# A change to a kernel

A Trainium2 kernel in raw Bass. Each change is traced through the code before it is run; then its result is given, and at the end why.

## The inputs

From the reference program:

~~~python
D_MODEL = 2048
BATCH = 1
SEQ = 256
DEPTH = 1
DEC_BATCH = 8
DEC_SEQ = 4
PAST_LEN = 256
PAGE_SIZE = 128
HEAD_DIM = 128
N_HEADS_TOTAL = D_MODEL // HEAD_DIM
N_HEADS_B = N_HEADS_TOTAL // 2
N_GROUPS_A = N_HEADS_TOTAL - N_HEADS_B
W_B = N_HEADS_B * HEAD_DIM
W_A = N_GROUPS_A * HEAD_DIM
D_MIX = W_A + W_B
CHUNK = 128
MOBA_BLOCK = 256
MOBA_TOPK = 3
MOBA_GATHER_ROWS = 64
NUM_BUCKETS = 32
MAX_DISTANCE = 1024
CONV_W = 3
D_FF = ((8 * D_MODEL // 3 + 127) // 128) * 128
ALPHA = (2 * DEPTH) ** 0.25
BETA = (8 * DEPTH) ** -0.25
LN_EPS = 1e-5
NEG_INF = -1e30
kernel_name = 'hymba_gmlp_moba_convffn_decoder_step'
_drawn_inputs = setup_inputs
def setup_inputs(seed: int = 0) -> dict:
    key = jax.random.key(seed)
    ks = jax.random.split(key, 32)
    f32 = jnp.float32
    n_pages = PAST_LEN // PAGE_SIZE
    n_used = DEC_BATCH * n_pages
    n_phys = n_used + max(1, n_used // 4)
    def nrm(k, shape, s):
        return jax.random.normal(k, shape, f32) * s
    page_table = jax.random.permutation(ks[0], n_phys)[:n_used].reshape(DEC_BATCH, n_pages).astype(jnp.int32)
    return {
        'x_prompt': nrm(ks[1], (BATCH, SEQ, D_MODEL), 1.0),
        'x_sample': nrm(ks[2], (DEC_BATCH, DEC_SEQ, D_MODEL), 1.0),
        'cache_k': nrm(ks[3], (DEPTH, n_phys, PAGE_SIZE, N_HEADS_B, HEAD_DIM), 1.0),
        'cache_v': nrm(ks[4], (DEPTH, n_phys, PAGE_SIZE, N_HEADS_B, HEAD_DIM), 1.0),
        'state_ffn_conv': nrm(ks[5], (DEPTH, DEC_BATCH, CONV_W - 1, 2 * D_FF), 1.0),
        'page_table': page_table,
        'c_prompt': nrm(ks[6], (BATCH, D_MODEL), 1.0),
        'c_sample': nrm(ks[7], (DEC_BATCH, D_MODEL), 1.0),
        'w_ada': nrm(ks[8], (DEPTH, D_MODEL, 6 * D_MODEL), 0.5 * D_MODEL ** -0.5),
        'b_ada': nrm(ks[9], (DEPTH, 6 * D_MODEL), 0.02),
        'w_in': nrm(ks[10], (DEPTH, D_MODEL, 3 * W_B + 2 * W_A), D_MODEL ** -0.5),
        'ln_sgu_g': 1.0 + nrm(ks[11], (DEPTH, W_A), 0.1),
        'ln_sgu_b': nrm(ks[12], (DEPTH, W_A), 0.02),
        'w_s': nrm(ks[13], (DEPTH, N_GROUPS_A, CHUNK, CHUNK), CHUNK ** -0.5),
        'b_s': 1.0 + nrm(ks[14], (DEPTH, N_GROUPS_A, CHUNK), 0.1),
        'rel_bias': nrm(ks[15], (NUM_BUCKETS, N_HEADS_B), 0.5),
        'norm_a_g': 1.0 + nrm(ks[16], (DEPTH, W_A), 0.1),
        'norm_b_g': 1.0 + nrm(ks[17], (DEPTH, W_B), 0.1),
        'w_out': nrm(ks[18], (DEPTH, D_MIX, D_MODEL), BETA * D_MIX ** -0.5),
        'ln1_g': 1.0 + nrm(ks[19], (DEPTH, D_MODEL), 0.1),
        'ln1_b': nrm(ks[20], (DEPTH, D_MODEL), 0.02),
        'w_up': nrm(ks[21], (DEPTH, D_MODEL, 2 * D_FF), D_MODEL ** -0.5),
        'w_conv': nrm(ks[22], (DEPTH, CONV_W, 2 * D_FF), CONV_W ** -0.5),
        'b_conv': nrm(ks[23], (DEPTH, 2 * D_FF), 0.02),
        'w_down': nrm(ks[24], (DEPTH, D_FF, D_MODEL), BETA * D_FF ** -0.5),
        'ln2_g': 1.0 + nrm(ks[25], (DEPTH, D_MODEL), 0.1),
        'ln2_b': nrm(ks[26], (DEPTH, D_MODEL), 0.02),
    }
def setup_inputs(seed=0):
    import zlib
    import numpy as np
    out = dict(_drawn_inputs(seed))
    spreads = {}
    factors = {'ln_sgu_b': 2.905,
     'b_s': 6.115,
     'norm_a_g': 5.522,
     'norm_b_g': 5.584,
     'ln1_b': 2.878,
     'b_conv': 8.0,
     'ln2_b': 2.907}
    for name, (base, spread) in spreads.items():
        noise = np.random.default_rng([zlib.crc32(name.encode()), seed]).standard_normal(out[name].shape)
        drawn = base * np.exp(spread * noise) if base else spread * noise
        out[name] = __import__('jax').numpy.asarray(drawn.astype(out[name].dtype))
    for name, factor in factors.items():
        out[name] = (out[name] * factor).astype(out[name].dtype)
    return out
~~~

## The kernel

This version passes the check below. Parts that the changes do not touch are left out, as marked.

~~~python
import math
from contextlib import ExitStack
import concourse.bass as bass
import numpy as np
from concourse import mybir
F32 = mybir.dt.float32
F32R = mybir.dt.float32r
I32 = mybir.dt.int32
ALU = mybir.AluOpType
ACT = mybir.ActivationFunctionType
AX = mybir.AxisListType
P = 128
D = 2048
SEQ = 256
NSEQ, TOK = 8, 4
SAMP = NSEQ * TOK
ROWS = SEQ + SAMP
HEADS = 8
PAST = 256
PAGES = 2
FF = 5504
KT = D // P
FT = FF // P
BUCKETS, MAXDIST = 32, 1024
ALPHA = 2.0 ** 0.25
# ... lines 26 to 29 left out
CW = UW - 2
TABLES = 1 + 4 * TOK
OUT_BANKS = (2, 3)
MODS = 9
SLAB = 2 * 4 * P
RING = 4
AHEAD = 3
# ... lines 37 to 46 left out
S_OUT = S_IN + IN_N
S_UP = [S_OUT + 32, S_OUT + 128, S_OUT + 224]
# ... lines 49 to 57 left out
ADA_STEPS = 16
A_UP = 160
A_LATE = 116
G1, SH2, SC2, G2 = 32, 48, 64, 80
HALF = 8
ADA_RING, BURST = 8, 4
MOD_UNITS = [(0, HALF, 0, 16), (8, HALF, 2, 18), (16, 16, 4, 20), (32, 16, 8, 24), (48, 16, G1, G1 + 4), (64, 16, 12, 28),
# ... lines 65 to 67 left out
U_LAST_IN, U_SC2, U_SH2B, U_SC2B = 7, 8, 9, 10
Q_UP = 11
# ... lines 70 to 80 left out
V_ADA, V_G1, V_B1, V_NA, V_NB, V_G2, V_B2, V_CONV = 0, 96, 112, 128, 136, 144, 160, 176
V_SG = V_CONV + 4 * 2 * FT
V_SB = V_SG + HEADS
V_ALL = V_SB + HEADS
# ... lines 85 to 112 left out
        self.eng, self.sem, self.n, self.it, self.per, self.start = eng, sem, 0, None, 0, 0
    def link(self, ins):
        self.n += 1
        ins.then_inc(self.sem, 1)
        self.eng.wait_ge(self.sem, self.n if self.it is None else self.it * self.per + self.n)
    def enter(self, it, per):
        self.it, self.per, self.start = it, per, self.n
    def leave(self, iterations):
        assert self.n - self.start == self.per, (self.n - self.start, self.per)
        self.n += self.per * (iterations - 1)
        self.it = None
def decoder_layer_program(nc, io, n_phys):
    with ExitStack() as ctx:
# ... lines 126 to 128 left out
        def place(name, shape, dt=F32, over=None):
            nonlocal top
            size = (4 * int(np.prod(shape[1:])) + 31) // 32 * 32
            offset = top if over is None else over
            if over is None:
                top += size
            assert offset + size <= SBUF_BYTES - 32, (name, offset + size)
            return nc.alloc_sbuf_tensor_at(name, shape, dt, offset=base + offset), offset
        T = KT * ROWS
        xT, _ = place("xT", [P, T])
        hH, o_h = place("hH", [P, T], F32R)
        hL, o_hl = place("hL", [P, T], F32R)
        modT, _ = place("modT", [P, 96 * MODS])
        vec, _ = place("vec", [P, V_ALL])
        cst, _ = place("cst", [P, C_ALL])
        ones, _ = place("ones", [P, P])
        cT, _ = place("cT", [P, KT * 32])
        raw, _ = place("raw", [P, RING * SLAB])
        wH, _ = place("wH", [P, RING * SLAB], F32R)
        wL, _ = place("wL", [P, RING * SLAB], F32R)
        ada, _ = place("ada", [P, RING * 1024])
        adaS, _ = place("adaS", [P, 512])
        past, o_past = place("past", [P, 2 * FT * 16])
        wsT, o_ws = place("wsT", [P, HEADS * P])
        bd, o_bd = place("bd", [SAMP, HEADS * SAMP])
        small, _ = place("small", [P, 160])
# ... lines 155 to 161 stand in the diff
        Vrm, o_v = place("Vrm", [P, 2 * 1024])
        Vn, o_vn = place("Vn", [P, 1024])
        VAs, o_vas = place("VAs", [SAMP, 1024])
        mix, _ = place("mix", [P, 32 * ROWS], F32R, over=o_proj)
        adaX, _ = place("adaX", [P, 2 * 1024], over=o_h + 4 * H_SLOTS * ROWS)
        adaY, _ = place("adaY", [P, 2 * 1024], over=o_hl + 4 * H_SLOTS * ROWS)
        H32, _ = place("H32", [P, 4 * ROWS], over=o_v)
        hot, _ = place("hot", [BUCKETS + 1, REL_N], over=o_vn)
        rbias, _ = place("rbias", [BUCKETS + 1, HEADS], over=o_vn + 1568)
        bvec, _ = place("bvec", [HEADS, 2 * REL_N], over=o_vn + 1632)
        RRb, _ = place("RRb", [P, ROWS], over=o_vas)
        RRa, _ = place("RRa", [P, ROWS], over=o_va + 6144 + 1536)
        VA0, _ = place("VA0", [P, 1024], over=o_h)
        VA1, _ = place("VA1", [P, 1024], over=o_hl)
        Lp, _ = place("Lp", [P, 2 * 384], over=o_va)
        Pp, _ = place("Pp", [P, 2 * 384], over=o_va + 3072)
        PTp, _ = place("PTp", [P, 2 * 384], over=o_va + 6144)
        BS, _ = place("BS", [P, 1024], over=o_vn)
        SG, _ = place("SG", [SAMP, 1024], over=o_s4)
        SH, _ = place("SH", [SAMP, 1024], over=o_past)
        SBi, _ = place("SBi", [P, 2 * ROWS], over=o_h)
        E4, _ = place("E4", [P, 2 * TOK], over=o_h + 2304)
        Qm, _ = place("Qm", [P, 2 * 256], over=o_h + 2336)
        Ls, _ = place("Ls", [P, 2 * ROWS], over=o_h + 4608)
        PTs, _ = place("PTs", [P, 4 * P], over=o_h + 6912)
        TB, _ = place("TB", [P, HEADS * 256], over=o_h + 9216)
        PN, _ = place("PN", [SAMP, 2 * P], over=o_h + 17408)
        KV0, _ = place("KV0", [P, 2048], over=o_hl + 9216)
        KV1, _ = place("KV1", [P, 2048], over=o_hl)
        PTm, _ = place("PTm", [P, 2 * 512], over=o_ws)
        OS, _ = place("OS", [P, 2 * P], over=o_bd)
        top = region
        ffH, _ = place("ffH", [P, 16 * ROWS], F32R)
        ffL, _ = place("ffL", [P, 16 * ROWS], F32R)
        U, _ = place("U", [P, 4 * UW])
        CV, o_cv = place("CV", [P, 4 * CW])
# ... lines 198 to 204 stand in the diff
        ident = cst[:, C_ID:C_ID + P]
        KV = (KV0, KV1)
        def sem(name):
            return ctx.enter_context(nc.semaphore(name))
        raw_in = [sem(f"raw_in{i}") for i in range(RING)]
        ada_in = [sem(f"ada_in{i}") for i in range(ADA_RING)]
        hi_done = sem("hi_done")
        split_done = sem("split_done")
# ... lines 213 to 215 left out
        bank_full = [sem(f"bank_full{i}") for i in range(8)]
# ... lines 217 to 223 left out
        gelu_ready, ws_ready = sem("gelu_ready"), sem("ws_ready")
        bvec_stored = sem("bvec_stored")
        sgu_in, table_in = sem("sgu_in"), sem("table_in")
        var_ready, va_sd, va_rs, va_ready, gm_ready = sem("var_ready"), sem("va_sd"), sem("va_rs"), sem("va_ready"), sem("gm_ready")
        vas_done = sem("vas_done")
        logit_ready, exp_ready, prob_ready = sem("logit_ready"), sem("exp_ready"), sem("prob_ready")
        kv_in, kv_used = [sem("kv_in0"), sem("kv_in1")], sem("kv_used")
        qm_ready, ptm_ready, pages_in, tails_stored = sem("qm_ready"), sem("ptm_ready"), sem("pages_in"), sem("tails_stored")
# ... lines 232 to 242 stand in the diff
        k_stored, v_stored, va_stored, stored = sem("k_stored"), sem("v_stored"), sem("va_stored"), sem("stored")
        taken, done = [1] * 5 + [0] * 3, [0] * 8
        JOBS = {}
        def take(pe, job, bank, it=0, per=0):
            if taken[bank]:
                pe.wait_ge(bank_free[bank], taken[bank] + it * per)
            JOBS[job] = (bank, done[bank], taken[bank], per)
            taken[bank] += 1
            return ps[:, bank, :]
        def fill(ins, job):
            done[JOBS[job][0]] += 1
            ins.then_inc(bank_full[JOBS[job][0]], 1)
        def filled(eng, job, it=0):
            bank, n, _, per = JOBS[job]
            eng.wait_ge(bank_full[bank], n + 1 + it * per)
            return ps[:, bank, :]
        def release(ins, job):
            ins.then_inc(bank_free[JOBS[job][0]], 1)
        def released(eng, job, it=0):
            bank, _, n, per = JOBS[job]
            eng.wait_ge(bank_free[bank], n + 1 + it * per)
        def tile(t, k, lo=0, hi=ROWS):
            return t[:, k * ROWS + lo:k * ROWS + hi]
        def tiles(t, k, n, lo=0, hi=ROWS):
            if isinstance(k, int):
                v = t[:, k * ROWS:(k + n) * ROWS]
            else:
                v = t[:, bass.ds(k * ROWS, n * ROWS)]
            return v.rearrange("p (k c) -> p k c", k=n)[:, :, lo:hi]
        def spread(ap, *dims):
            return bass.AP(ap.tensor, ap.offset, [list(ap.ap[0])] + [list(d) for d in dims])
        def mods(k, n):
            if isinstance(k, int):
                v = modT[:, k * MODS:(k + n) * MODS]
            else:
                v = modT[:, bass.ds(k * MODS, n * MODS)]
            return (spread(v, [MODS, n], [0, SEQ]),
                    spread(v.rearrange("p (k c) -> p k c", k=n)[:, :, 1:MODS], [MODS, n], [1, NSEQ], [0, TOK]))
        def by_seq(v, n):
            return v.rearrange("p k (n t) -> p k n t", t=TOK)
# ... lines 283 to 288 left out
        def mix_lo(k):
            return tile(mix, 24 + k if k < 8 else k - 8)
        def mixed(k):
# ... lines 292 to 297 stand in the diff
        block = ctx.enter_context(nc.Block())
        @block.tensor
        def _(pe):
            def products(s, i, rhs_hi, rhs_lo, banks, first, last, ktiles=2, taking=None):
                pe.wait_ge(split_done, s + 1)
                n = len(banks)
                for t in range(n):
                    for kk in range(ktiles):
# ... lines 306 to 312 left out
                        mm = nc.tensor.matmul(out, wH[:, w:w + P], rhs_hi(kk), start=False, stop=stop)
# ... lines 314 to 337 left out
            def ada_next(a):
                q = max(u for u in range(len(MOD_UNITS)) if MOD_UNITS[u][0] <= a)
                first, n, _, _ = MOD_UNITS[q]
                step = ada_half_slab if n == HALF else ada_slab
                if a == MOD_UNITS[2][0]:
                    released(pe, "bias")
                if a == MOD_UNITS[U_SC2][0]:
                    released(pe, "s PN")
                step(a % ADA_RING, ada_turn_of(a), a - first, max(q - 1, 0) if q < U_SC2 else q, ada_bank(q))
# ... lines 347 to 352 left out
            def ada_turn(copies, job, it=0, per=0, blocks=2, bank=7):
                pe.wait_ge(adaS_ready, copies + 1)
                b = take(pe, job, bank, it, per)
                for j in range(blocks):
                    mm = nc.tensor.transpose(b[:, j * P:(j + 1) * P], adaS[:, j * P:(j + 1) * P], ident)
                fill(mm, job)
# ... lines 359 to 413 left out
                    fill(nc.tensor.matmul(b[0:HEADS, 0:REL_N], rbias[:, :], hot[:, :], start=True, stop=True), "bias")
# ... lines 415 to 549 left out
            for h in range(HEADS):
                hh, hq = divmod(h, 4)
                mm = nc.tensor.matmul(ps[32 * hq:32 * hq + 32, hh, 0:P], PN[0:SAMP, hh * P + 32 * hq:hh * P + 32 * hq + 32],
# ... lines 553 to 565 left out
            def turn_rows(g, ln):
                pe.wait_ge(s4_ready, 4 * ln + g + 1)
                for r, bank in enumerate((4, 5, 7)):
                    n = P if r < 2 else SAMP
                    b = take(pe, ("rows", ln, g, r), bank)
# ... lines 571 to 585 stand in the diff
                        pe.wait_ge(m_split, 17)
                    products(S_OUT + 16 + 4 * g + j, j, lambda kk: mix_hi(8 + 2 * j + kk), lambda kk: mix_lo(8 + 2 * j + kk),
                             range(4), j == 0, j == 3, taking=lambda t: take(pe, ("out", g, t), t))
# ... lines 589 to 591 left out
            a = MOD_UNITS[U_SC2B][0]
            for k in range(4):
                ada_next(a + k)
# ... lines 595 to 611 stand in the diff
            def after_loop(banks, per, iterations):
                for bank in banks:
# ... lines 614 to 626 stand in the diff
                else:
                    with pe.Fori(0, UP_GROUPS[ph]) as g:
                        up_group(g * 8 + S_UP[ph], 0, ("up", ph), g, 1)
# ... lines 630 to 639 left out
                else:
                    for g in range(4):
                        for j in range(6):
                            if g == 0:
                                pe.wait_ge(ff_ready, GROUPS_BEFORE[2] + j + 1)
                            products(S_DN[2] + 6 * g + j, 6 * g + j, lambda kk: tile(ffH, 2 * j + kk),
                                     lambda kk: tile(ffL, 2 * j + kk), range(4), j == 0, j == 5, ktiles=2 if j < 5 else 1,
                                     taking=lambda t: take(pe, ("down", 2, g, t), t))
# ... lines 648 to 654 stand in the diff
                if not isinstance(s, int) or s >= RING:
                    sp.wait_ge(split_done, s - RING + 1)
                src = source[bass.ds(index, 1), :, :].rearrange("a p c -> (a p) c") if not isinstance(index, int) else source[index, :, :]
                sp.dma_start(raw[:, slot * SLAB:slot * SLAB + cols], src).then_inc(raw_in[slot], 16)
            def load_ada(a, slot):
                if not isinstance(a, int) or a >= A_UP:
                    sp.wait_ge(ada_used, a - RING + 1)
# ... lines 662 to 705 left out
            for g in range(4):
                for j in range(6):
                    s = S_DN[2] + 6 * g + j
                    if j < 5:
# ... lines 710 to 715 stand in the diff
                return small[:, 140 + i:141 + i]
            def hi(s, n4, slot, cols=SLAB):
                act.wait_ge(raw_in[slot], n4 * 16 + 16)
                if not isinstance(s, int) or s >= RING:
                    act.wait_ge(used, s - RING + 1)
                o = slot * SLAB
                nc.scalar.activation(wH[:, o:o + cols], raw[:, o:o + cols], ACT.Copy).then_inc(hi_done, 1)
            def hi_ahead(s0, n0, i):
                j = i + AHEAD
                hi(s0 + j, n0 + j // RING, j % RING)
# ... lines 726 to 879 left out
            for i in range(IN_N + 1):
# ... lines 881 to 891 left out
                if i == 7:
                    act.dma_start(xT[:, 4 * ROWS:], io["xT"][:, 4 * ROWS:]).then_inc(x_rest_in, 16)
# ... lines 894 to 898 left out
            attention()
            def out_rest():
# ... lines 901 to 946 stand in the diff
                act.wait_ge(tails_ready, G + 1)
                act.wait_ge(pads_set, 1)
                for n, t in enumerate(banks):
# ... lines 950 to 957 left out
            def up_silu(G, gg, halves=2):
# ... lines 959 to 961 left out
                act.wait_ge(ff32_ready, G + 1)
                nc.scalar.activation(tiles(ffH, gg * 2, halves), tiles(Ff, 0, halves), ACT.Copy).then_inc(ffH_ready, 1)
# ... lines 964 to 978 stand in the diff
                else:
                    s1, count, G1st, job = s0, UP_GROUPS[ph], G0, ("up", ph)
                with act.Fori(0, count) as g:
# ... lines 982 to 999 left out
                else:
                    for g in range(4):
                        for j in range(6):
                            q = 6 * g + j
# ... lines 1004 to 1017 stand in the diff
            vec_tt, vec_ts, vec_stt = nc.vector.tensor_tensor, nc.vector.tensor_scalar, nc.vector.scalar_tensor_tensor
            def lo(s, slot, cols=SLAB):
                dve.wait_ge(hi_done, s + 1)
                o = slot * SLAB
                vec_tt(wL[:, o:o + cols], raw[:, o:o + cols], wH[:, o:o + cols].bitcast(F32), ALU.subtract).then_inc(split_done, 1)
            def mod_finish(job, bases, it=0, gate=False, n=4):
                def entries(t, base_tile, w, at=0):
                    if isinstance(base_tile, int):
                        return t[:, at + base_tile * w:at + (base_tile + n) * w]
                    return t[:, bass.ds(base_tile * w + at, n * w)]
                b = filled(dve, job, it)
                for q, base_tile in enumerate(bases):
                    if n == 2:
                        ins = vec_tt(spread(entries(modT, base_tile, MODS), [MODS, 2], [1, MODS]), spread(b[:, 64 * q:64 * q + 1], [32, 2], [1, MODS]),
                                     spread(entries(vec, base_tile, 1, V_ADA), [1, 2], [0, MODS]), ALU.add)
                    else:
                        ins = vec_tt(spread(entries(modT, base_tile, MODS), [2 * MODS, 2], [MODS, 2], [1, MODS]),
                                     spread(b[:, 64 * q:64 * q + 1], [32, 2], [P, 2], [1, MODS]),
                                     spread(entries(vec, base_tile, 1, V_ADA), [2, 2], [1, 2], [0, MODS]), ALU.add)
                release(ins, job)
                released(dve, job, it)
                if gate:
                    for base_tile in bases:
                        v = entries(modT, base_tile, MODS)
                        ins = vec_ts(v, v, 1.0 / ALPHA, None, ALU.mult)
                    steps.link(ins)
# ... lines 1044 to 1186 left out
                    release(nc.vector.tensor_copy(bvec[:, REL_N:2 * REL_N], b[0:HEADS, 0:REL_N]), "bias")
# ... lines 1188 to 1337 left out
            vec_tt(m, m, spread(vec[:, V_NB:V_NB + 1], [1, 8], [0, SAMP]), ALU.mult).then_inc(m_ready, 1)
            dve.wait_ge(mH_ready, 17)
            vec_tt(tiles(mix, 0, 8, SEQ, ROWS), m, tiles(mix, 8, 8, SEQ, ROWS).bitcast(F32), ALU.subtract).then_inc(m_split, 1)
# ... lines 1341 to 1347 stand in the diff
                    vec_tt(by_seq(tiles(S4, t, 1, SEQ, ROWS), 1), by_seq(ps[:, t:t + 1, SEQ:ROWS], 1), mods(n, 1)[1], ALU.mult)
                    ins = vec_stt(tile(S4, t, 0, SEQ), ps[:, t, 0:SEQ], modT[:, n * MODS:n * MODS + 1], tile(xT, 4 * g + t, 0, SEQ),
                                  ALU.mult, ALU.add)
                    release(ins, job(t))
                released(dve, job(3))
                vec_tt(tiles(S4, 0, 4, SEQ, ROWS), tiles(S4, 0, 4, SEQ, ROWS), tiles(xT, 4 * g, 4, SEQ, ROWS), ALU.add).then_inc(s4_ready, 1)
# ... lines 1354 to 1387 stand in the diff
                if q in (U_SC2, U_SC2B):
                    released(dve, ("turn", q))
                    fold_norm(q == U_SC2B)
            for g in range(4):
                for j in range(1, 5):
# ... lines 1393 to 1417 stand in the diff
                    both = [2 * pair, 2 * pair + 1][:halves]
                    for t in both:
                        released(dve, (job, t), it)
                    cv, u = lambda t: CV[:, t * CW:(t + 1) * CW], lambda t, d: U[:, t * UW + d:t * UW + d + CW]
                    for t in both:
                        ins = vec_ts(cv(t), u(t, 0), cw[:, 4 * t:4 * t + 1], cw[:, 4 * t + 3:4 * t + 4], ALU.mult, ALU.add)
                    steps.link(ins)
                    for t in both:
                        ins = vec_stt(cv(t), u(t, 1), cw[:, 4 * t + 1:4 * t + 2], cv(t), ALU.mult, ALU.add)
                    steps.link(ins)
                    for t in both:
                        ins = vec_stt(cv(t), u(t, 2), cw[:, 4 * t + 2:4 * t + 3], cv(t), ALU.mult, ALU.add)
                    ins.then_inc(conv_ready, 1)
            def gated(G, gg, halves):
# ... lines 1432 to 1434 left out
                rows = lambda x: spread(x[:, :, SEQ + 2:SEQ + 3], [CW, halves], [TOK + 2, NSEQ], [1, TOK])
                vec_tt(tiles(Ff, 0, halves, 0, SEQ), a[:, :, 0:SEQ], v[:, :, 0:SEQ], ALU.mult)
                vec_tt(by_seq(tiles(Ff, 0, halves, SEQ, ROWS), halves), rows(a), rows(v), ALU.mult).then_inc(ff32_ready, 1)
                dve.wait_ge(ffH_ready, G + 1)
                vec_tt(tiles(ffL, gg * 2, halves), tiles(Ff, 0, halves), tiles(ffH, gg * 2, halves).bitcast(F32),
                       ALU.subtract).then_inc(ff_ready, 1)
            def accumulate(g, ph, td, s_last):
                S4d = tiles(S4, 0, 4, SEQ, ROWS)
# ... lines 1443 to 1449 stand in the diff
                    vec_tt(by_seq(S4d[:, t:t + 1, :], 1), by_seq(ps[:, t:t + 1, SEQ:ROWS], 1), gates, ALU.mult)
                    if t == 0:
                        dve.wait_ge(dve_step, g + steps.n)
                    x = xT[:, bass.ds(g * (4 * ROWS) + t * ROWS, SEQ)]
                    release(vec_stt(x, ps[:, t, 0:SEQ], small[:, 148 + t:149 + t], x, ALU.mult, ALU.add), ("down", ph, t))
                released(dve, ("down", ph, 3), g)
                x = tiles(xT, g * 4, 4, SEQ, ROWS)
                vec_tt(x, x, S4d, ALU.add)
# ... lines 1458 to 1473 stand in the diff
                for count, s1, G1st, job in loops:
                    with dve.Fori(0, count) as g:
                        steps.enter(g, 4)
# ... lines 1477 to 1499 left out
                else:
                    for g in range(4):
                        for j in range(6):
                            q = 6 * g + j
                            s = S_DN[2] + q + AHEAD
                            if j == 5:
# ... lines 1506 to 1516 stand in the diff
            pool.sem_inc(tails_ready, 1)
            pool.dma_start(cst[:, 0:P], io["cst"][:, 0:P]).then_inc(small_in, 16)
            pool.dma_start(vec[:, 0:V_G1], io["vec"][:, 0:V_G1]).then_inc(small_in, 16)
            pool.wait_ge(h32_ready, 1)
            pool.dma_start(hot[:, :], io["hot"][:, :]).then_inc(bias_in, 16)
            pool.dma_start(rbias[:, :], io["rbias"][:, :]).then_inc(bias_in, 16)
            pool.dma_start(pages[:, :], io["pages"][:, :]).then_inc(pages_in, 16)
            pool.dma_start(cst[:, P:], io["cst"][:, P:]).then_inc(rest_in, 16)
# ... lines 1525 to 1581 left out
            def group(G, job, it, halves=2):
                pool.wait_ge(conv_ready, G * 2 + 2)
                for pair, first in ((0, G * 2), (1, G * 2 + FT)):
                    copy(spread(U[:, 2 * pair * UW + SEQ + 2:2 * pair * UW + SEQ + 3], [UW, halves], [TOK + 2, NSEQ], [1, 2]),
                         spread(flat(past, first, 16, halves), [16, halves], [2, NSEQ], [1, 2]))
                    ins = copy(cw[:, 8 * pair:8 * pair + 4 * halves], flat(taps, first, 4, halves))
                ins.then_inc(past_ready, 1)
                for pair, first in ((0, G * 2), (1, G * 2 + FT)):
# ... lines 1590 to 1594 left out
                    ins = copy(spread(e.rearrange("p (k c) -> p k c", k=halves)[:, :, 2:18], [18, halves], [2, NSEQ], [1, 2]),
# ... lines 1596 to 1603 left out
            for ph in (1, 2):
                with pool.Fori(0, UP_GROUPS[ph]) as g:
                    group(g + GROUPS_BEFORE[ph], ("up", ph), g)
# ... lines 1607 to 1619 stand in the diff
            pool.wait_ge(va_stored, 16)
def kernel(**inputs):
# ... lines 1622 to 1650 left out
        _, n, first, second = unit
# ... lines 1652 to 1654 left out
    units = MOD_UNITS + [(0, ADA_STEPS, n, n + 4) for n in (G2, G2 + 8)]
# ... lines 1656 to 1660 left out
    vec = np.concatenate([col(a["b_ada"]), col(a["ln1_g"]), col(a["ln1_b"]), col(a["norm_a_g"]), col(a["norm_b_g"]),
                          col(a["ln2_g"]), col(a["ln2_b"]), taps, col(a["ln_sgu_g"]), col(a["ln_sgu_b"])], 1)
# ... lines 1663 to 1684 left out
    io = {k: nc.dram_tensor(k, v.shape, mybir.dt.from_np(v.dtype), kind="ExternalInput").ap() for k, v in arrays.items()}
    io.update({k: nc.dram_tensor(k, s, F32, kind="ExternalOutput").ap() for k, s in outs.items()})
# ... lines 1687 to 1701 left out
~~~

## The check

Each version is built for the chip and then run in the instruction-level simulator with its race detector on. The run must end, and the outputs must be finite and agree with the reference within bounds. A version can fail by a data race, a semaphore race, a deadlock, NaN or inf, wrong values, a read of memory that it has not written, or a refusal by the build. The simulator fills memory that was never written with NaN and refuses most reads of bytes that still belong to an earlier tile. The race detector takes semaphore waits and drains, with what follows from them, as order. Queue order serves between TensorE's matmuls and transposes, except in the row-tile case below; on another engine it does not order a compute instruction's write after an earlier compute instruction's read, whatever the distance. It also counts as data races, when nothing orders them, two engines on one PSUM bank and 32-partition quadrant, reads included; two matmuls from different row tiles of one tiling mode into one bank and quadrant; and two Pool instructions in which different Q7 cores both read or both write the same 16 partitions, the cores being counted from each operand's start partition. A wait on an engine's compute instruction covers its earlier compute instructions. Most reads of SBUF or PSUM bytes last written under another tensor's name are refused, padding included.

## Change 1, to the kernel above

~~~diff
--- before.py
+++ after.py
@@ -155,7 +155,6 @@
         cw, _ = place("cw", [P, 16])
         pages, _ = place("pages", [1, 16], I32)
         S4, o_s4 = place("S4", [P, 4 * ROWS])
-        RN, _ = place("RN", [P, 2 * ROWS], over=o_s4)
         region = top
         proj, o_proj = place("proj", [P, 40 * ROWS])
         o_va = o_proj + 4 * 32 * ROWS
@@ -198,7 +197,9 @@
         SA, o_sa = place("SA", [P, 2 * CW])
         Ff, _ = place("Ff", [P, 2 * ROWS])
         E, _ = place("E", [P, 2 * FT * 18])
-        DG, _ = place("DG", [P, 6 * P], over=o_cv)
+        o_ffl = region + 4 * 16 * ROWS
+        rows_1 = (place("XA0", [P, D], over=o_ffl)[0], place("XA1", [P, D], over=o_ffl + 4 * D)[0], place("XA2", [SAMP, D], over=o_vn)[0])
+        rows_2 = (place("XB0", [P, D], over=o_h)[0], place("XB1", [P, D], over=o_hl)[0], place("XB2", [SAMP, D], over=o_h + 4 * D)[0])
         H2, _ = place("H2", [P, 4 * ROWS], over=o_sa)
         ps = ctx.enter_context(nc.psum_tensor("ps", [P, 8, 512], F32))
         bias_rows = nc.dram_tensor("bias_rows", [2 * HEADS, REL_N], F32, kind="Internal").ap()
@@ -232,11 +233,8 @@
         s_logit, s_exp, s_prob = sem("s_logit"), sem("s_exp"), sem("s_prob")
         sq_ready, m_ready, mH_ready, m_split = (
             sem("sq_ready"), sem("m_ready"), sem("mH_ready"), sem("m_split"))
-        s4_ready, s4_copied = sem("s4_ready"), sem("s4_copied")
-        last_scaled, last_centred = sem("last_scaled"), sem("last_centred")
-        ln_var, ln_sd, diag_ready = sem("ln_var"), sem("ln_sd"), sem("diag_ready")
-        xn_ready, x1_ready = sem("xn_ready"), sem("x1_ready")
-        h2_prompt, h2_32, h2H, h2_ready = sem("h2_prompt"), sem("h2_32"), sem("h2H"), sem("h2_ready")
+        s4_ready, ln_var, ln_sd, xn_ready = sem("s4_ready"), sem("ln_var"), sem("ln_sd"), sem("xn_ready")
+        h2_prompt, h2_32, h2H, h2_ready, samples_read = sem("h2_prompt"), sem("h2_32"), sem("h2H"), sem("h2_ready"), sem("samples_read")
         pads_set, past_ready, tails_ready = sem("pads_set"), sem("past_ready"), sem("tails_ready")
         conv_ready, silu_ready, ff32_ready, ffH_ready, ff_ready = (
             sem("conv_ready"), sem("silu_ready"), sem("ff32_ready"), sem("ffH_ready"), sem("ff_ready"))
@@ -292,6 +290,8 @@
             return tile(proj, 24 + k if k < 8 else k - 8)
         def width(k):
             return ROWS if k < 8 else SEQ
+        def row_block(ln, r, lo, hi):
+            return (rows_1, rows_2)[ln][r][:, lo:hi]
         def in_done(eng, p):
             for t in range(4):
                 released(eng, ("in", LAST, 4 * p + t))
@@ -571,15 +571,14 @@
                     for t in range(4):
                         mm = nc.tensor.transpose(b[0:n, t * P:(t + 1) * P], tile(S4, t, r * P, r * P + n), ident)
                     fill(mm, ("rows", ln, g, r))
-            def spread_rows(ln):
-                pe.wait_ge(diag_ready, ln + 1)
-                for j in range(2):
-                    b = take(pe, ("ln", ln, j), 4 + j)
+            def turn_back(ln, c, banks):
+                pe.wait_ge(xn_ready, 8 * ln + c + 1)
+                for k in (2 * c, 2 * c + 1):
+                    b = take(pe, ("back", ln, k), banks[k % len(banks)])
                     for r in range(3):
                         n = P if r < 2 else SAMP
-                        mm = nc.tensor.matmul(b[:, r * P:r * P + n], ones[0:n, :], DG[0:n, (2 * r + j) * P:(2 * r + j) * P + n],
-                                              start=True, stop=True)
-                    fill(mm, ("ln", ln, j))
+                        mm = nc.tensor.transpose(b[:, r * P:r * P + n], row_block(ln, r, k * P, (k + 1) * P), ident[0:n, 0:n])
+                    fill(mm, ("back", ln, k))
             for g in range(4):
                 for j in range(4):
                     if g == 0 and j == 0:
@@ -595,17 +594,28 @@
             turn_rows(3, 0)
             for k in range(4, 8):
                 ada_next(a + k)
-            spread_rows(0)
-            for k in range(8, 16):
+            for k in range(8, 12):
                 ada_next(a + k)
-            ada_turn(U_SC2B, ("turn", U_SC2B))
-            def up_group(s, i0, job, it, per, halves=2, units=None):
+            turn_back(0, 0, (4, 5, 7))
+            for k in range(12, 16):
+                ada_next(a + k)
+            turn_back(0, 1, (4, 5, 7))
+            def behind_first(j):
+                if j == 0:
+                    ada_turn(U_SC2B, ("turn", U_SC2B), bank=6)
+                if j + 2 < 8:
+                    turn_back(0, j + 2, (4, 5, 7))
+            def up_group(s, i0, job, it, per, halves=2, units=None, behind=None):
                 banks, deep = ([0, 1, 2, 3], 2) if halves == 2 else ([0, 2], 4)
                 n = KT // deep
                 for j in range(n):
-                    pe.wait_ge(h2_ready, (j * deep + deep - 1) // 4 + 1)
+                    pe.wait_ge(h2_ready, (j * deep + deep - 1) // 2 + 1)
                     products(s + j, i0 + j, lambda kk: tile(hH, deep * j + kk), lambda kk: tile(hL, deep * j + kk),
                              banks, j == 0, j == n - 1, ktiles=deep, taking=lambda t: take(pe, (job, banks[t]), banks[t], it, per))
+                    if behind is not None:
+                        behind(j)
+                    if j == BURST - 1 and units == 0 and i0 == 0:
+                        released(pe, ("turn", U_SC2B))
                     if units is not None and j % BURST == BURST - 1:
                         for k in range(i0 + j - BURST + 1, i0 + j + 1):
                             ada_slab(k % RING, units * 4 + ada_turn_of(A_UP + k), k, units + Q_UP)
@@ -614,13 +624,12 @@
                     taken[bank] += per * (iterations - 1)
             for ph in range(3):
                 if ph == 0:
-                    with pe.Fori(0, 2) as u:
-                        up_group(u * 16 + S_UP[0], 0, ("up", 0, "a"), u, 2, units=u)
-                        up_group(u * 16 + S_UP[0] + 8, 8, ("up", 0, "b"), u, 2, units=u)
-                        ada_turn(u + Q_UP, ("turn up",), u, 1)
-                    after_loop(range(4), 2, 2)
-                    after_loop([7], 1, 2)
-                    done[7] += 1
+                    up_group(S_UP[0], 0, ("up", 0, "a"), 0, 2, units=0, behind=behind_first)
+                    up_group(S_UP[0] + 8, 8, ("up", 0, "b"), 0, 2, units=0)
+                    ada_turn(Q_UP, ("turn up", 0))
+                    up_group(S_UP[0] + 16, 0, ("up", 0, "a2"), 0, 2, units=1)
+                    up_group(S_UP[0] + 24, 8, ("up", 0, "b2"), 0, 2, units=1)
+                    ada_turn(Q_UP + 1, ("turn up", 1))
                     with pe.Fori(0, 4) as g:
                         up_group(g * 8 + S_UP[0] + 32, 0, ("up", 0, "c"), g, 1)
                     after_loop(range(4), 1, 4)
@@ -648,7 +657,8 @@
                             if g and j == 2:
                                 turn_rows(g - 1, 1)
                     turn_rows(3, 1)
-                    spread_rows(1)
+                    for c in range(8):
+                        turn_back(1, c, (0, 1, 2, 3, 4, 5, 6, 7))
         @block.sync
         def _(sp):
             def load(s, source, index, slot, cols=SLAB):
@@ -710,6 +720,11 @@
                         load(s, io["w_down"], 64 + 5 * g + j, s % RING)
                     else:
                         load(s, io["w_down_tail"], g, s % RING, SLAB // 2)
+            for c in range(8):
+                released(sp, ("back", 1, 2 * c))
+                released(sp, ("back", 1, 2 * c + 1))
+                sp.dma_start(io["yT"][:, c * 2 * ROWS:(c + 1) * 2 * ROWS], xT[:, c * 2 * ROWS:(c + 1) * 2 * ROWS]).then_inc(stored, 16)
+            sp.wait_ge(stored, 16 * 8)
         @block.scalar
         def _(act):
             def eps_col(i):
@@ -901,46 +916,46 @@
                 for g in range(4):
                     for j in range(1, 5):
                         out_step(16 + 4 * g + j)
+                        if g and j == 2:
+                            copy_rows(g - 1, 0)
                         if S_OUT + 16 + 4 * g + j in TURN_AT:
                             unit_copy(TURN_AT[S_OUT + 16 + 4 * g + j])
-                        if g and j == 1:
-                            copy_sum(g - 1, 0)
-            def copy_sum(g, ln):
-                act.wait_ge(s4_ready, 4 * ln + g + 1)
-                nc.scalar.activation(tiles(xT, 4 * g, 4), tiles(S4, 0, 4), ACT.Copy).then_inc(s4_copied, 1)
+            def copy_rows(g, ln):
+                for r in range(3):
+                    n = P if r < 2 else SAMP
+                    b = filled(act, ("rows", ln, g, r))
+                    release(nc.scalar.activation(row_block(ln, r, g * 512, (g + 1) * 512), b[0:n, :], ACT.Copy), ("rows", ln, g, r))
             out_rest()
-            def normalise(ln, scale_at, bias_at):
-                copy_sum(3, ln)
+            def deviation(ln):
+                copy_rows(3, ln)
                 act.wait_ge(ln_var, ln + 1)
-                nc.scalar.activation(small[:, 130:133], small[:, 126:129], ACT.Sqrt, bias=eps_col(1)).then_inc(ln_sd, 1)
-                b = filled(act, ("ln", ln, 0))
-                release(nc.scalar.activation(RN[:, 0:ROWS], b[:, 0:ROWS], ACT.Copy), ("ln", ln, 0))
-                def affine(b4):
-                    if ln and b4 == 3:
-                        act.wait_ge(last_centred, 1)
-                    else:
-                        act.wait_ge(xn_ready, 4 * ln + b4 + 1)
-                    for k in range(4 * b4, 4 * b4 + 4):
-                        y = nc.scalar.activation(tile(xT, k), tile(xT, k), ACT.Identity, scale=vec[:, scale_at + k:scale_at + k + 1],
-                                                 bias=vec[:, bias_at + k:bias_at + k + 1])
-                    y.then_inc(x1_ready, 1)
-                return affine
-            affine = normalise(0, V_G1, V_B1)
-            for b4 in range(4):
-                if b4 == 1:
+                nc.scalar.activation(small[:, 130:133], spread(small[:, 135:136], [2, 3]), ACT.Sqrt, bias=eps_col(1)).then_inc(ln_sd, 1)
+            def affine(ln, k):
+                scale_at, bias_at = ((V_G1, V_B1), (V_G2, V_B2))[ln]
+                b = filled(act, ("back", ln, k))
+                ins = nc.scalar.activation(tile(xT, k), b[:, 0:ROWS], ACT.Identity, scale=vec[:, scale_at + k:scale_at + k + 1],
+                                           bias=vec[:, bias_at + k:bias_at + k + 1])
+                return ins
+            deviation(0)
+            for c in range(8):
+                if c >= 2:
+                    act.wait_ge(h2_ready, c - 1)
+                act.wait_ge(samples_read, c + 1)
+                for t in range(2):
+                    k = 2 * c + t
+                    s, o = (SC2 + k) * MODS, (SH2 + k) * MODS
+                    b = filled(act, ("back", 0, k))
+                    y = nc.scalar.activation(tile(H2, 2 * (c % 2) + t, 0, SEQ), b[:, 0:SEQ], ACT.Identity, scale=modT[:, s:s + 1], bias=modT[:, o:o + 1])
+                y.then_inc(h2_prompt, 1)
+                act.wait_ge(h2_prompt, c + 1)
+                act.wait_ge(h2_32, c + 1)
+                nc.scalar.activation(tiles(hH, 2 * c, 2), tiles(H2, 2 * (c % 2), 2), ACT.Copy).then_inc(h2H, 1)
+                for t in range(2):
+                    release(affine(0, 2 * c + t), ("back", 0, 2 * c + t))
+                if c == 1:
                     unit_copy(U_SC2B)
-                act.wait_ge(xn_ready, b4 + 1)
-                if b4:
-                    act.wait_ge(h2_ready, b4)
-                for t in range(4):
-                    s, c = (SC2 + 4 * b4 + t) * MODS, (SH2 + 4 * b4 + t) * MODS
-                    y = nc.scalar.activation(tile(H2, t, 0, SEQ), tile(xT, 4 * b4 + t, 0, SEQ), ACT.Identity,
-                                             scale=modT[:, s:s + 1], bias=modT[:, c:c + 1])
-                y.then_inc(h2_prompt, 1)
-                act.wait_ge(h2_prompt, b4 + 1)
-                act.wait_ge(h2_32, b4 + 1)
-                nc.scalar.activation(tiles(hH, 4 * b4, 4), tiles(H2, 0, 4), ACT.Copy).then_inc(h2H, 1)
-                affine(b4)
+                if c >= 3:
+                    hi_ahead(S_UP[0], S_UP[0] // 4, c - 2)
             def up_rows(G, job, it, s_last, td, halves=2):
                 banks = [0, 1, 2, 3] if halves == 2 else [0, 2]
                 act.wait_ge(conv_ready, G * 2 + 2)
@@ -964,15 +979,16 @@
             for ph in range(3):
                 s0, td, G0 = S_UP[ph], TD_UP[ph], GROUPS_BEFORE[ph]
                 if ph == 0:
-                    with act.Fori(0, 2) as u:
+                    for u in range(2):
                         for i in range(1, 17):
                             half = i // 8 - 1
                             if i == 16:
-                                act.wait_ge(bank_full[7], u + JOBS[("turn up",)][1])
+                                filled(act, ("turn up", u - 1) if u else ("turn", U_SC2B))
                                 ada_copy(u * 16 + (A_UP + 16))
                             if i % 8 == 0:
                                 up_rows(u * 2 + half, ("up", 0, "ab"[half]), u, u * 16 + (s0 + i - 1), u * 6 + (td + 3 * half))
-                            hi_ahead(u * 16 + s0, u * 4 + s0 // 4, i)
+                            if u or i > 5:
+                                hi_ahead(u * 16 + s0, u * 4 + s0 // 4, i)
                             if i % 8 == 0:
                                 up_silu(u * 2 + half, u * 2 + half)
                     s1, count, G1st, job, td = s0 + 32, 4, 4, ("up", 0, "c"), td + 12
@@ -1004,14 +1020,12 @@
                             if 0 < q < 24 - AHEAD:
                                 s = S_DN[2] + q + AHEAD
                                 hi(s, s // 4, s % 4, slab_columns(s))
-                            if g and j == 0:
-                                copy_sum(g - 1, 1)
-            affine = normalise(1, V_G2, V_B2)
-            for b4 in range(4):
-                affine(b4)
-                act.wait_ge(x1_ready, 4 + b4 + 1)
-                act.dma_start(io["yT"][:, b4 * 4 * ROWS:(b4 + 1) * 4 * ROWS], xT[:, b4 * 4 * ROWS:(b4 + 1) * 4 * ROWS]).then_inc(stored, 16)
-            act.wait_ge(stored, 16 * 4)
+                            if g and j == 3:
+                                copy_rows(g - 1, 1)
+            deviation(1)
+            for k in range(KT):
+                if k < 10 or k % 2 == 0:
+                    release(affine(1, k), ("back", 1, k))
         @block.vector
         def _(dve):
             steps = Steps(dve, dve_step)
@@ -1341,7 +1355,8 @@
             out_step(16)
             def residual(g, ln, job, gate_tile, td, s_last):
                 if ln or g:
-                    dve.wait_ge(s4_copied, 4 * ln + g)
+                    for r in range(3):
+                        filled(dve, ("rows", ln, g - 1, r) if g else ("rows", 0, 3, r))
                 for t in range(4):
                     tile_filled(t, td, s_last)
                     n = gate_tile + 4 * g + t
@@ -1354,34 +1369,24 @@
             def row_statistics(g, ln):
                 for r in range(3):
                     n, job = P if r < 2 else SAMP, ("rows", ln, g, r)
-                    b = filled(dve, job)
-                    release(nc.vector.bn_stats(small[0:n, 50 + 24 * r + 6 * g:56 + 24 * r + 6 * g], b[0:n, :]), job)
+                    released(dve, job)
+                    ins = nc.vector.bn_stats(small[0:n, 50 + 24 * r + 6 * g:56 + 24 * r + 6 * g], row_block(ln, r, g * 512, (g + 1) * 512))
+                return ins
             def normalise(ln):
-                row_statistics(3, ln)
-                released(dve, ("rows", ln, 3, 2))
+                steps.link(row_statistics(3, ln))
                 for r in range(3):
                     n = P if r < 2 else SAMP
                     ins = nc.vector.bn_aggr(small[0:n, 134 + 2 * r:136 + 2 * r], small[0:n, 50 + 24 * r:74 + 24 * r])
-                steps.link(ins)
-                nc.vector.tensor_copy(small[:, 126:129], spread(small[:, 135:136], [2, 3])).then_inc(ln_var, 1)
+                ins.then_inc(ln_var, 1)
                 dve.wait_ge(ln_sd, ln + 1)
                 steps.link(nc.vector.reciprocal(small[:, 142:145], small[:, 130:133]))
                 steps.link(vec_stt(small[:, 145:148], spread(small[:, 134:135], [2, 3]), -1.0, small[:, 142:145], ALU.mult, ALU.mult))
+            def scale_rows(ln, c):
                 for r in range(3):
                     n = P if r < 2 else SAMP
-                    for j in range(2):
-                        ins = vec_ts(DG[0:n, (2 * r + j) * P:(2 * r + j) * P + n], ident[0:n, 0:n],
-                                     small[0:n, 142 + 3 * j + r:143 + 3 * j + r], None, ALU.mult)
-                ins.then_inc(diag_ready, 1)
-                b = filled(dve, ("ln", ln, 1))
-                dve.wait_ge(s4_copied, 4 * ln + 4)
-                release(nc.vector.tensor_copy(RN[:, ROWS:2 * ROWS], b[:, 0:ROWS]), ("ln", ln, 1))
-                released(dve, ("ln", ln, 0))
-                released(dve, ("ln", ln, 1))
-            def centre(b4, ln):
-                x = tiles(xT, 4 * b4, 4)
-                steps.link(vec_tt(x, x, spread(RN[:, 0:1], [0, 4], [1, ROWS]), ALU.mult))
-                vec_tt(x, x, spread(RN[:, ROWS:ROWS + 1], [0, 4], [1, ROWS]), ALU.add).then_inc(xn_ready, 1)
+                    x = row_block(ln, r, c * 256, (c + 1) * 256)
+                    ins = vec_ts(x, x, small[0:n, 142 + r:143 + r], small[0:n, 145 + r:146 + r], ALU.mult, ALU.add)
+                ins.then_inc(xn_ready, 1)
             def unit_finish(q):
                 _, _, first, second = MOD_UNITS[q]
                 mod_finish(("turn", q), (first, second))
@@ -1393,25 +1398,30 @@
                     if j == 4:
                         residual(g, 0, lambda t: ("out", g, t), G1, TD_OUT_B + 3 * g, S_OUT + 19 + 4 * g)
                     out_step(16 + 4 * g + j)
-                    if g and j == 2:
+                    if g and j == 3:
                         row_statistics(g - 1, 0)
                     if S_OUT + 16 + 4 * g + j in TURN_AT:
                         unit_finish(TURN_AT[S_OUT + 16 + 4 * g + j])
             normalise(0)
-            centre(0, 0)
-            for b4 in range(4):
-                samp, x = by_seq(tiles(H2, 0, 4, SEQ, ROWS), 4), by_seq(tiles(xT, 4 * b4, 4, SEQ, ROWS), 4)
-                dve.wait_ge(xn_ready, b4 + 1)
-                if b4:
-                    dve.wait_ge(h2_ready, b4)
-                steps.link(vec_tt(samp, x, mods(SC2 + 4 * b4, 4)[1], ALU.mult))
-                vec_tt(samp, samp, mods(SH2 + 4 * b4, 4)[1], ALU.add).then_inc(h2_32, 1)
-                if b4 < 3:
-                    centre(b4 + 1, 0)
-                if b4 == 1:
+            for c in range(3):
+                scale_rows(0, c)
+            for c in range(8):
+                samples = by_seq(tiles(H2, 2 * (c % 2), 2, SEQ, ROWS), 2)
+                for t in range(2):
+                    k = 2 * c + t
+                    b = filled(dve, ("back", 0, k))
+                    ins = vec_tt(samples[:, t:t + 1], by_seq(b[:, SEQ:ROWS].rearrange("p (k c) -> p k c", k=1), 1), mods(SC2 + k, 1)[1], ALU.mult)
+                ins.then_inc(samples_read, 1)
+                dve.wait_ge(samples_read, c + 1)
+                vec_tt(samples, samples, mods(SH2 + 2 * c, 2)[1], ALU.add).then_inc(h2_32, 1)
+                if c + 3 < 8:
+                    scale_rows(0, c + 3)
+                if c == 2:
                     unit_finish(U_SC2B)
-                dve.wait_ge(h2H, b4 + 1)
-                vec_tt(tiles(hL, 4 * b4, 4), tiles(H2, 0, 4), tiles(hH, 4 * b4, 4).bitcast(F32), ALU.subtract).then_inc(h2_ready, 1)
+                dve.wait_ge(h2H, c + 1)
+                vec_tt(tiles(hL, 2 * c, 2), tiles(H2, 2 * (c % 2), 2), tiles(hH, 2 * c, 2).bitcast(F32), ALU.subtract).then_inc(h2_ready, 1)
+                if c >= 3:
+                    lo(S_UP[0] + c - 2 + AHEAD, (c - 2 + AHEAD) % RING)
             def convolve(G, job, it, halves):
                 dve.wait_ge(past_ready, G + 1)
                 for pair in range(2):
@@ -1443,7 +1453,8 @@
                 for t in range(4):
                     tile_filled(t, td, s_last)
                     if t == 0:
-                        dve.wait_ge(x1_ready, 4)
+                        for k in range(KT):
+                            released(dve, ("back", 0, k))
                         nc.vector.tensor_copy(small[:, 148:152], spread(modT[:, bass.ds(g * (4 * MODS) + G2 * MODS, 1)], [MODS, 4])).then_inc(dve_step, 1)
                         steps.n += 1
                     gates = spread(modT[:, bass.ds(g * (4 * MODS) + ((G2 + t) * MODS + 1), 1)], [MODS, 1], [1, NSEQ], [0, TOK])
@@ -1458,16 +1469,15 @@
             for ph in range(3):
                 s0, G0 = S_UP[ph], GROUPS_BEFORE[ph]
                 if ph == 0:
-                    with dve.Fori(0, 2) as u:
-                        steps.enter(u, 9)
+                    for u in range(2):
                         for i in range(1, 17):
                             if i % 8 == 0:
                                 convolve(u * 2 + i // 8 - 1, ("up", 0, "ab"[i // 8 - 1]), u, 2)
-                            lo(u * 16 + (s0 + i + AHEAD), (i + AHEAD) % RING)
+                            if u or i > 5:
+                                lo(u * 16 + (s0 + i + AHEAD), (i + AHEAD) % RING)
                             if i % 8 == 0:
                                 gated(u * 2 + i // 8 - 1, u * 2 + i // 8 - 1, 2)
-                        mod_finish(("turn up",), (u * 8 + G2, u * 8 + (G2 + 4)), u, gate=True)
-                        steps.leave(2)
+                        mod_finish(("turn up", u), (u * 8 + G2, u * 8 + (G2 + 4)), gate=True)
                     loops = [(4, s0 + 32, 4, ("up", 0, "c"))]
                 else:
                     loops = [(UP_GROUPS[ph], s0, G0, ("up", ph))]
@@ -1506,11 +1516,14 @@
                                 residual(g, 1, lambda t: ("down", 2, g, t), G2, TD_DN[2] + 3 * g, S_DN[2] + 6 * g + 5)
                             if 0 < q < 24 - AHEAD:
                                 lo(s, s % RING, slab_columns(s))
-                            if g and j == 3:
+                            if g and j == 4:
                                 row_statistics(g - 1, 1)
             normalise(1)
-            for b4 in range(3):
-                centre(b4, 1)
+            for c in range(8):
+                scale_rows(1, c)
+            for k in (11, 13, 15):
+                b = filled(dve, ("back", 1, k))
+                release(vec_ts(tile(xT, k), b[:, 0:ROWS], vec[:, V_G2 + k:V_G2 + k + 1], vec[:, V_B2 + k:V_B2 + k + 1], ALU.mult, ALU.add), ("back", 1, k))
         @block.gpsimd
         def _(pool):
             copy = nc.gpsimd.tensor_copy
@@ -1607,13 +1620,6 @@
             group(GROUPS_BEFORE[2] + 5, ("up tail",), 0, 1)
             pool.wait_ge(tails_ready, GROUPS_BEFORE[2] + 7)
             pool.dma_start(io["tails"][:, :], E[:, :]).then_inc(tails_stored, 16)
-            pool.wait_ge(s4_copied, 8)
-            released(pool, ("ln", 1, 0))
-            released(pool, ("ln", 1, 1))
-            x = tiles(xT, 12, 4)
-            nc.gpsimd.tensor_tensor(x, x, spread(RN[:, 0:1], [0, 4], [1, ROWS]), ALU.mult).then_inc(last_scaled, 1)
-            pool.wait_ge(last_scaled, 1)
-            nc.gpsimd.tensor_tensor(x, x, spread(RN[:, ROWS:ROWS + 1], [0, 4], [1, ROWS]), ALU.add).then_inc(last_centred, 1)
             pool.wait_ge(tails_stored, 16)
             pool.wait_ge(k_stored, 16)
             pool.wait_ge(v_stored, 16)
~~~

### Trace

1. Hunks in order.
 - RN and DG go. XA0/XA1 are placed at region+18432 and +26624, XA2 over o_vn. XB0, XB2 go over hH and XB1 over hL.
 - Semaphores s4_copied, last_*, diag_ready and x1_ready go; samples_read comes.
 - PE: spread_rows becomes turn_back (banks 4, 5, 7, or 0..7 at the end). The U_SC2B turn moves to bank 6 inside the first up group, h2_ready counts two tiles, and the two-trip loop is unrolled.
 - SP stores yT in eight pieces.
 - ACT: copy_rows, deviation, affine from PSUM, the H2 loop by pairs, five hi_ahead calls moved.
 - DVE: row statistics from SBUF, scale_rows, sample rows from PSUM, five lo calls moved, three final tiles.
 - Pool: its part of the last normalisation goes.

2. Overlays, with ROWS = 288 and a tile of 1152 bytes. `mix` is 32 tiles from region; XA0 and XA1 cover region+18432..34816, within tiles 16..31. Does the second half of the out product read these? `mix_lo(k)` for k ≥ 8 gives tiles 0..7, and the printed sample split pairs tiles 0..7 with high parts in 8..15. The definition of mix_hi is left out, but that pairing puts both operands below byte 18432. Tiles 24..31 belong to k < 8, issued earlier. The first copy_rows waits for a rows transpose, issued after those matmuls, and the Trainium skill's TensorE page says matmuls complete in program order. That closes on the rows fill.

3. XA2 is 8192 bytes from o_vn = region+54272, through VAs to 62464. E starts after U, CV, SA and Ff. UW is left out, but 258+48 = 306 columns fits the code, which puts E near region+51360..57552, so it shares bytes with XA2. Can Pool write E while XA2 is still read? Tails come from U, which ACT fills in up_rows after the first up group's banks are full. Those fills come at j = 7; the last turn_back(0, 7) is at j = 5 of the same PE stream. The exact tail waits are left out, but the data flow fixes the order.
 VAs may also still be leaving by the DMA that counts va_stored; its source line is left out. RRb already overwrites the first part of VAs in the passing version, so an earlier wait for that source is implied, and copy_rows comes after the mix that RRb feeds. No printed line contradicts this.

4. XB0 and XB2 span 0..16384 of hH's 18432 bytes, XB1 the first 8192 of hL. Their last readers are up products, before every rows transpose of the last down phase. Each 512-column piece is written by copy_rows under its own name before use. Closed.

5. Row statistics: `released(dve, job)` waits for the ACT copy of each r. `steps.link(row_statistics(3, ln))` waits for the last bn_stats, covering the earlier ones, before bn_aggr. ln_var sits on the last bn_aggr, and ACT then reads columns 135, 137, 139. The old copy read the same column set on all partitions, so initialisation is unchanged. reciprocal and stt are linked before scale_rows. Closed.

6. Could the PE/ACT/DVE pipeline deadlock? Banks are k%3 of (4, 5, 7).
 - c=0: k=0,1 on 4,5. DVE reads samples, ACT follows and releases both.
 - turn_back 1: k=2 on 7, k=3 on 4, which needs k=0 released in ACT c=0; that needs only h2_32 = 1.
 - up j=0 needs h2_ready 1, then the turn needs unit_copy at the end of ACT c=1. ACT c=1 needs k=2,3, already issued. No cycle.
 - turn_back 2: k=4 on 5 after k=1, k=5 on 7 after k=2. DVE c=2 then runs unit_finish; the turn is already issued.
 - Middle, j=3: h2_ready 4; k=10 on 5 after k=7 (ACT c=3), k=11 on 7 after k=8 (ACT c=4). k=8,9 were issued at j=2. ACT's hi_ahead at c=3 is slab s0+4, needing slab s0 used at j=0.
 - Last, j=5: k=14 on 7 after k=11, k=15 on 4 after k=12 (ACT c=6), filled at j=4. ACT c=7 asks slab s0+8, needing s0+4 used at j=4.
 DVE's lo calls give s0+4..s0+8 at c=3..7; `if u or i > 5` skips exactly i=1..5. No cycle appears.

7. Are two engines on one bank in this loop? DVE reads columns SEQ..ROWS and ACT reads 0..SEQ of the same bank, and simultaneous reads count as a conflict. `act.wait_ge(samples_read, c + 1)` stands before every ACT read; the increment is on the second DVE product. A reused bank is refilled only after affine's release, which follows both ACT reads. Closed.

8. H2 has two halves of two tiles. At c=2 DVE overwrites the samples of c=0, which its own subtraction read; queue order does not serve. DVE waited for samples_read 2 at c=1, on an instruction after that subtraction, and the back fill for c=2 follows PE's wait for h2_ready 1. ACT waits `h2_ready, c - 1`, covering its own earlier hH copy through h2H. H2 over SA and Ff is reused only after all h2_ready counts, through the up banks. Closed.

9. Modulation: c=4 first uses tiles 8..15 of SC2, and unit_finish runs at c=2 on DVE. ACT's wait for samples_read 5 covers it.

10. Bank 6: the added `released(pe, ("turn", U_SC2B))` stands before the next ada_slab at j=3. ada_bank is left out, but that guard fits an accumulator in bank 6. ada_turn waits adaS_ready, so ACT has copied the old accumulation. `filled(act, ...)` before ada_copy keeps adaS until the earlier turn has read it. Closed.

11. Counters of the unrolled loop: a, b, a2, b2 take n, n+1, n+2, n+3. Consumers use job "a" with it=1, per=2, giving n+2, which is a2. Steps: 4+4+1 = 9 per trip, now counted directly. Bank 7 gets its second turn by a real fill, so the old `done[7] += 1` is not missed. Agreement.

12. The r=2 transpose has 32 input partitions, identity 32×32 and output 128×32: legal, all from row tile 0. DVE sample products have one PSUM input. GpSimd touches no PSUM.

13. xT: affine writes each tile after rows fills that follow s4_ready, so residual's reads are finished. accumulate waits for the release of all sixteen back jobs. residual's wait on rows fills protects S4 from PE reads, and ACT no longer reads S4.

14. ACT copy_rows at j=2 precedes unit_copy of that step. Whether PE could put an ada_turn ahead of the matching turn_rows depends on left-out lines and TURN_AT, so nothing is shown against it.

15. End: PE fills banks 0..7 twice; k=11, 13, 15 go to DVE, on banks 3, 5, 7, each after ACT's release of k-8. ACT covers 0..9, 10, 12, 14. SP waits both tiles of each pair, and 8×16 on stored. Complete; the same bank never has two readers at once.

16. No fault follows from the printed lines. The riskiest new access is the shared PSUM bank read by DVE and ACT, closed by `act.wait_ge(samples_read, c + 1)`. What remains open is the hidden placement of the rows turns in the out phase and the VAs store. A pass is forecast.

Verdict before the run: it passes the check (chance of passing: 82 in 100).

### Result

The version passed the check. It also gave the right result on a Trainium2 chip.

## Why change 1 passed

A near version deadlocked:

~~~text
DeadlockException: Deadlock detected!
simulate(): machine quiescent with 25 timeline(s) still parked — deadlock:
  core 0 I-10501: parked on SemWait { wait: SyncWait { sync_type: semaphore, id: 117, ant_name: Some("bank_full0"), wait_mode: sem_ge_imm, wait_value: Some(7), wait_reg: None }, receive_overhead_ns: 8 }
  core 0 I-12755: parked on SemWait { wait: SyncWait { sync_type: semaphore, id: 120, ant_name: Some("bank_full3"), wait_mode: sem_ge_imm, wait_value: Some(3), wait_reg: None }, receive_overhead_ns: 7 }
[cut]
~~~

From that version to this one:

~~~diff
--- before.py
+++ after.py
@@ -235,5 +235,4 @@
             sem("sq_ready"), sem("m_ready"), sem("mH_ready"), sem("m_split"))
         s4_ready, ln_var, ln_sd, xn_ready = sem("s4_ready"), sem("ln_var"), sem("ln_sd"), sem("xn_ready")
-        y_act, y_dve = sem("y_act"), sem("y_dve")
         h2_prompt, h2_32, h2H, h2_ready, samples_read = sem("h2_prompt"), sem("h2_32"), sem("h2H"), sem("h2_ready"), sem("samples_read")
         pads_set, past_ready, tails_ready = sem("pads_set"), sem("past_ready"), sem("tails_ready")
@@ -723,7 +722,6 @@
                         load(s, io["w_down_tail"], g, s % RING, SLAB // 2)
             for c in range(8):
-                sp.wait_ge(y_act, 2 * c + 2 if c < 5 else 5 + c)
-                if c >= 5:
-                    sp.wait_ge(y_dve, c - 4)
+                released(sp, ("back", 1, 2 * c))
+                released(sp, ("back", 1, 2 * c + 1))
                 sp.dma_start(io["yT"][:, c * 2 * ROWS:(c + 1) * 2 * ROWS], xT[:, c * 2 * ROWS:(c + 1) * 2 * ROWS]).then_inc(stored, 16)
             sp.wait_ge(stored, 16 * 8)
@@ -1028,5 +1026,5 @@
             for k in range(KT):
                 if k < 10 or k % 2 == 0:
-                    affine(1, k).then_inc(y_act, 1)
+                    release(affine(1, k), ("back", 1, k))
         @block.vector
         def _(dve):
@@ -1526,5 +1524,5 @@
             for k in (11, 13, 15):
                 b = filled(dve, ("back", 1, k))
-                vec_ts(tile(xT, k), b[:, 0:ROWS], vec[:, V_G2 + k:V_G2 + k + 1], vec[:, V_B2 + k:V_B2 + k + 1], ALU.mult, ALU.add).then_inc(y_dve, 1)
+                release(vec_ts(tile(xT, k), b[:, 0:ROWS], vec[:, V_G2 + k:V_G2 + k + 1], vec[:, V_B2 + k:V_B2 + k + 1], ALU.mult, ALU.add), ("back", 1, k))
         @block.gpsimd
         def _(pool):
~~~

The easiest place to break is the final turn-back. `turn_back(1, c, (0, 1, 2, 3, 4, 5, 6, 7))` sends sixteen tiles through eight banks, so k = 8 reuses bank 0 while k = 0 still counts as taken. `take` issues `pe.wait_ge(bank_free[bank], taken[bank] + it * per)`, and in the printed lines only `release` raises `bank_free`.

The line that keeps it right is `release(affine(1, k), ("back", 1, k))` on ACT, which covers k = 0 to 7, the first use of each bank. The deciding rule, that a bank is retaken only after its earlier job was released, comes from the code.

In the near version the same instruction carried `.then_inc(y_act, 1)` instead, so nothing freed bank 0 and TensorE could never fill k = 8. ACT, after tiles 0 to 7, then waits on bank 0, and DVE, whose first tile is k = 11, waits on bank 3. The message shows parks on `bank_full0` (I-10501) and `bank_full3` (I-12755), which are those banks. It names no engine and its remaining entries are cut, so the pairing and TensorE's own park are likely rather than shown. The values 7 and 3 cannot be recounted from the printed lines.

The passing version also gave the right result on a chip.

The trace in hindsight. The forecast was right. Step 15 decided it: DVE's tiles 11, 13 and 15 lie on banks 3, 5 and 7, "each after ACT's release of k-8"; it named the release whose absence hung the near version. It applied this only to DVE's tiles, although k = 8 on bank 0 meets the same wait first.



Step 2 (`mix_hi`), step 3 (`UW`, the VAs store), step 9 (the extent of the unit), step 10 (`ada_bank`) and step 14 (`TURN_AT`) rested on left-out lines. The pass settles, for the simulator, the doubts about the VAs store and the placement of the rows turns; the chip run separately gave right values.

To carry over. When a change sends more jobs than banks through a counted take and release scheme, check that the last reader of each first-round job increments the same `bank_free` semaphore that the second-round `take` waits on, and not a new semaphore in its place.
